# A change to a kernel

A Trainium2 kernel in Tile. Each change is traced through the code before it is run; then its result is given, and at the end why.

## The inputs

From the reference program:

~~~python
D_MODEL = 1024
BATCH = 1
SEQ = 512
DEPTH = 1
GRID_W = 64
CTX_LEN = 256
D_MIX = D_MODEL
D_POOL = D_MIX // 2
POOL_WINDOWS = (2, 4, 8, 16)
POOL_GW = D_POOL // len(POOL_WINDOWS)
D_ATTN = D_MIX - D_POOL
NA_HEADS = 8
NA_HEAD_DIM = D_ATTN // NA_HEADS
NA_KH_MAX = 8
NA_KW = 16
D_IN = D_POOL + 3 * D_ATTN
PEER_HEADS = 8
PEER_NKEYS = 128
PEER_N_EXPERTS = PEER_NKEYS * PEER_NKEYS
PEER_TOPK = 16
PEER_DKEY = 256
PEER_TOKEN_BLOCK = 128
N_MOD = 6
EPS = 1e-6
kernel_name = 'hybrid_pool_natten_peer_dit_layer'
_drawn_inputs = setup_inputs
def setup_inputs(seed: int = 0) -> dict:
    key = jax.random.key(seed)
    ks = jax.random.split(key, 18)
    f32 = jnp.float32
    D = D_MODEL
    def nrm(k, shape, s):
        return jax.random.normal(k, shape, f32) * s
    return {
        'x': nrm(ks[0], (BATCH, SEQ, D), 1.0),
        'c': nrm(ks[1], (BATCH, D), 1.0),
        'ctx': nrm(ks[2], (BATCH, CTX_LEN, D), 1.0),
        'c_ctx': nrm(ks[3], (D,), 1.0),
        'ada_w': nrm(ks[4], (DEPTH, D, N_MOD * D), 0.5 * D ** -0.5),
        'ada_b': nrm(ks[5], (DEPTH, N_MOD * D), 0.01),
        'norm1_g': 1.0 + nrm(ks[6], (DEPTH, D), 0.05),
        'w_in': nrm(ks[7], (DEPTH, D, D_IN), D ** -0.5),
        'pool_w': nrm(ks[8], (DEPTH, len(POOL_WINDOWS), POOL_GW, POOL_GW), POOL_GW ** -0.5),
        'pool_scale': 1.0 + nrm(ks[9], (DEPTH, D_POOL), 0.1),
        'na_rpb': nrm(ks[10], (DEPTH, NA_HEADS, 2 * NA_KH_MAX - 1, 2 * NA_KW - 1), 0.2),
        'w_out': nrm(ks[11], (DEPTH, D_MIX, D), D_MIX ** -0.5),
        'norm2_g': 1.0 + nrm(ks[12], (DEPTH, D), 0.05),
        'peer_wq': nrm(ks[13], (DEPTH, D, PEER_HEADS * PEER_DKEY), D ** -0.5),
        'peer_keys': nrm(ks[14], (DEPTH, PEER_HEADS, 2, PEER_NKEYS, PEER_DKEY // 2), (PEER_DKEY // 2) ** -0.5),
        'peer_u': nrm(ks[15], (DEPTH, PEER_N_EXPERTS, D), D ** -0.5),
        'peer_v': nrm(ks[16], (DEPTH, PEER_N_EXPERTS, D), 0.5),
        'final_g': 1.0 + nrm(ks[17], (D,), 0.05),
    }
def setup_inputs(seed=0):
    import zlib
    import numpy as np
    out = dict(_drawn_inputs(seed))
    spreads = {}
    factors = {'ctx': 2.667, 'ada_b': 4.277, 'norm1_g': 4.156, 'na_rpb': 8.0, 'norm2_g': 2.827}
    for name, (base, spread) in spreads.items():
        noise = np.random.default_rng([zlib.crc32(name.encode()), seed]).standard_normal(out[name].shape)
        drawn = base * np.exp(spread * noise) if base else spread * noise
        out[name] = jnp.asarray(drawn.astype(out[name].dtype))
    for name, factor in factors.items():
        out[name] = (out[name] * factor).astype(out[name].dtype)
    return out
~~~

## The kernel

This version passes the check below. Parts that the changes do not touch are left out, as marked.

~~~python
from contextlib import ExitStack
import concourse.bass as bass
import concourse.tile as tile
from concourse import mybir
F32 = mybir.dt.float32
F32R = mybir.dt.float32r
BF = mybir.dt.bfloat16
F16 = mybir.dt.float16
I32 = mybir.dt.int32
U32 = mybir.dt.uint32
AF = mybir.ActivationFunctionType
OP = mybir.AluOpType
AX = mybir.AxisListType
P = 128
D = 1024
KC = D // P
SEQ = 512
CTX = 256
H = 8
NK = 128
TOPK = 16
EPS = 1e-6
NEG = -1e30
TD = 384
NAHEAD = 48
# ... lines 26 to 31 stand in the diff
NCAND = sum(SIZES)
WINDOWS = (2, 4, 8, 16)
def build(tc, A, out, taps=None):
    nc = tc.nc
    es = ExitStack()
    with es:
        _build(tc, nc, es, A, out, taps or {})
def _build(tc, nc, es, A, out, taps):
    PS = bass.MemoryType.PSUM
    persist = es.enter_context(tc.tile_pool(name="persist", bufs=1))
    stream = es.enter_context(tc.tile_pool(name="stream", bufs=1))
    dram = es.enter_context(tc.tile_pool(name="dram", bufs=1, space=bass.MemoryType.DRAM))
    ps1 = es.enter_context(tc.tile_pool(name="ps1", bufs=2, space=PS))
    def tap(name, ap):
        if name in taps:
            nc.sync.dma_start(taps[name], ap)
    act = nc.scalar.activation
    def mm3(o, lh, ll, rh, rl, start, stop):
        nc.tensor.matmul(o, lh, rh, start=start, stop=False)
        nc.tensor.matmul(o, lh, rl, start=False, stop=False)
        nc.tensor.matmul(o, ll, rh, start=False, stop=stop)
    def split(x, hi, lo):
        act(hi, x, AF.Copy)
        nc.vector.tensor_sub(lo, x, hi.bitcast(F32))
    dma_engines = [nc.sync]
    def load_raw(src, eng=None):
        t = stream.tile([P, KC, 256], F32, tag="raw", name="raw", bufs=3)
        (eng or nc.sync).dma_start(t, src)
        return t
    def load_split(src):
        t = load_raw(src)
        hi = stream.tile([P, KC, 256], F32R, tag="whi", name="whi", bufs=2)
        lo = stream.tile([P, KC, 256], F32R, tag="wlo", name="wlo", bufs=2)
        split(t, hi, lo)
        return hi, lo
    identf = persist.tile([P, P], F32, name="identf")
    nc.sync.dma_start(identf, A["ident"])
    small = persist.tile([P, 128], F32, name="small")
    nc.sync.dma_start(small, A["small"])
    g1T, g2T, psc, adab = small[:, 0:8], small[:, 8:16], small[:, 16:20], small[:, 20:68]
    edge = persist.tile([P, 64], F32, name="edge")
    nc.sync.dma_start(edge, A["edge"])
    mhalf = persist.tile([P, 8], F32, name="mhalf")
    nc.vector.memset(mhalf, -0.5)
    xq = [persist.tile([P, D], F32, name=f"xq{t}") for t in range(4)]
    modT = persist.tile([P, 48, 2], F32, name="modT")
    front = ExitStack()
    fp = front.enter_context(tc.tile_pool(name="front", bufs=1))
    psf = front.enter_context(tc.tile_pool(name="psf", bufs=2, space=PS))
    ccr = fp.tile([P, 16], F32, name="ccr")
    nc.sync.dma_start(ccr, A["cc"])
    cc = fp.tile([P, KC, 2], F32, name="cc")
    ccf = cc.rearrange("p k c -> p (k c)")
    et = fp.tile([P, 16], F32, name="et")
    act(et, ccr, AF.Exp, scale=-1.0)
# ... lines 87 to 103 stand in the diff
    for t in range(2):
        c_ = fp.tile([P, D], F32, tag="cx", name="cx", bufs=2)
        nc.scalar.dma_start(c_, A["ctx"][t * P:(t + 1) * P, :])
        cxt.append(c_)
    am1 = fp.tile([P, KC, 2], F32, name="am1")
    nc.vector.tensor_scalar_add(am1, modT[:, 8:16, :], 1.0)
    nc.vector.tensor_mul(am1, am1, g1T[:, :, None].to_broadcast([P, KC, 2]))
    def rstd_of(x, pool):
        st = pool.tile([P, 2], F32, tag="st", name="st", bufs=4)
        scr = pool.tile([P, D], BF, tag="pool", name="sq", bufs=3)
        act(scr, x, AF.Square, accum_out=st[:, 0:1])
        nc.vector.tensor_scalar(st[:, 1:2], st[:, 0:1], 1.0 / D, EPS, op0=OP.mult, op1=OP.add)
        nc.gpsimd.tensor_tensor(st[:, 0:1], st[:, 1:2], mhalf[:, 0:1], op=OP.pow)
        return st[:, 0:1]
    def norm_T(tiles, a_of, b_of, hi, lo, runs, pool, pst, keep=None):
        n = len(tiles)
        dg = pool.tile([P, 4, P], F32, tag="pr", name="dg", bufs=3)
        for t, x in enumerate(tiles):
            r = rstd_of(x, pool)
            nc.vector.tensor_scalar(dg[:, t, :], identf, r, None, op0=OP.mult)
        for k in range(KC):
            pt = pst.tile([P, 512], F32, tag="T", name="pT")
            for t in range(n):
                nc.tensor.matmul(pt[:, t * P:(t + 1) * P], tiles[t][:, k * P:(k + 1) * P], dg[:, t, :],
                                 start=True, stop=True)
            tmp = pool.tile([P, 512], F32, tag="pr", name="htmp", bufs=3)
            for dst, src in runs:
                act(dst(tmp), src(pt), AF.Identity, bias=b_of(k), scale=a_of(k))
            w = n * P
            nc.vector.tensor_copy(hi[:, k, :w], tmp[:, :w])
# ... lines 134 to 141 stand in the diff
    hlo = persist.tile([P, KC, SEQ], F32R, tag="hlo", name="hlo")
    def edges(t):
        return t.rearrange("p (a c) -> p a c", c=64)[:, ::7, :]
    norm_T(xq, lambda k: am1[:, k, 0:1], lambda k: modT[:, k, 0:1], hhi, hlo,
           [(lambda t: t[:, 64:448], lambda p: p[:, 0:384]),
# ... lines 147 to 158 stand in the diff
        nc.scalar.dma_start(pw, A["pool_w"][g])
        s = fp.tile([P, 528], F32, tag="pool", name="pl", bufs=3)
        nc.vector.tensor_add(s[:, 1:528], x[:, 0:527], x[:, 1:528])
        lo_, hi_ = 1, 528
        step = 1
        while step * 2 < w:
            s2 = fp.tile([P, 528], F32, tag="pool", name="pl", bufs=3)
            a, b = lo_ + step, hi_ - step
            nc.vector.tensor_add(s2[:, a:b], s[:, a - step:b - step], s[:, a + step:b + step])
            s, lo_, hi_, step = s2, a, b, step * 2
        hw = w // 2
        nc.vector.tensor_mul(s[:, 8:8 + hw], s[:, 8:8 + hw], edge[:, g * 16:g * 16 + hw])
        nc.vector.tensor_mul(s[:, 520 - hw:520], s[:, 520 - hw:520], edge[:, g * 16 + 8:g * 16 + 8 + hw])
        po = fp.tile([P, 512], F32, tag="pool", name="po", bufs=3)
        sv = s[:, 8:520].rearrange("p (r c) -> p c r", c=64)
        xv = x[:, 8:520].rearrange("p (r c) -> p c r", c=64)
        pv = po.rearrange("p (c r) -> p c r", r=8)
        for d0, s0, n in ((0, 8, 48), (48, 0, 8), (56, 56, 8)):
            nc.vector.scalar_tensor_tensor(pv[:, d0:d0 + n, :], sv[:, s0:s0 + n, :], 1.0 / w, xv[:, s0:s0 + n, :],
                                           op0=OP.mult, op1=OP.subtract)
        pt = ps1.tile([P, 512], F32, tag="p1", name="pp")
# ... lines 180 to 284 stand in the diff
        for t in range(4):
# ... lines 286 to 292 stand in the diff
            nc.vector.tensor_add(xq[t][:, cs], xq[t][:, cs], tmp[:, :256])
    for t in range(4):
        tap(f"x1_{t}", xq[t])
    hhi = persist.tile([P, KC, SEQ], F32R, tag="hhi", name="h2hi")
    hlo = persist.tile([P, KC, SEQ], F32R, tag="hlo", name="h2lo")
    h2D = persist.tile([P, D], F32, tag="row", name="h2D")
    def keepD(k, tmp):
        pt = psf.tile([P, 512], F32, tag="O", name="pD")
        nc.tensor.transpose(pt[:, 0:P], tmp[:, 384:512], identf)
        act(h2D[:, k * P:(k + 1) * P], pt[:, 0:P], AF.Copy)
    norm_T(xq, lambda k: a2[:, k:k + 1], lambda k: modT[:, 24 + k, 0:1], hhi, hlo,
           [(lambda t: t, lambda p: p)], fp, psf, keepD)
    tap("h2D", h2D)
    front.close()
    late = es.enter_context(tc.tile_pool(name="late", bufs=1))
    w_dram = dram.tile([NTB, P, NK, TW], F32, name="w_dram")
    a_dram = dram.tile([max(NAHEAD // 2, 1), P, 2, TD], F32, name="a_dram")
    useq = {}
    def prod1(i):
        if i % 2 == 0:
            useq[i // 2] = load_split(A["u4"][i // 2])
        whi, wlo = useq[i // 2]
        cs = slice((i % 2) * P, (i % 2) * P + P)
        pt = ps1.tile([P, 512], F32, tag="p1", name="pa")
        for k in range(KC):
            mm3(pt[:, :TD], whi[:, k, cs], wlo[:, k, cs], hhi[:, k, :TD], hlo[:, k, :TD], k == 0, k == KC - 1)
        return pt
    route = ExitStack()
    kp = route.enter_context(tc.tile_pool(name="route", bufs=1))
    psk = route.enter_context(tc.tile_pool(name="psk", bufs=2, space=PS))
    rank = kp.tile([P, 32], F32, name="rank")
    nc.sync.dma_start(rank, A["rank"])
    rankb = kp.tile([P, 2, 16], F16, name="rankb")
    nc.vector.tensor_copy(rankb, rank.rearrange("p (a r) -> p a r", r=16))
    SV = [kp.tile([P, 16, 16], F32, name=f"sv{t}") for t in range(4)]
    SI = [kp.tile([P, 16, 16], U32, name=f"si{t}") for t in range(4)]
    TBS = (3, 0, 1, 2)
    score = ExitStack()
    qp = score.enter_context(tc.tile_pool(name="score", bufs=1))
    for q in range(4):
        qT = []
        for hp in range(4 * q, 4 * q + 4):
            if hp % 2 == 0:
                whi, wlo = load_split(A["wq"][hp // 2])
                kt = qp.tile([P, 2, NK], F32, tag="keys", name="keys", bufs=3)
                nc.scalar.dma_start(kt, A["keys"][:, hp:hp + 2, :])
            pt = ps1.tile([P, 512], F32, tag="p1", name="pq")
            cs = slice((hp % 2) * P, (hp % 2) * P + P)
            for k in range(KC):
                mm3(pt, whi[:, k, cs], wlo[:, k, cs], hhi[:, k, :], hlo[:, k, :], k == 0, k == KC - 1)
            t_ = qp.tile([P, SEQ], F32, tag="qT", name="pqT", bufs=5)
            act(t_, pt, AF.Copy)
            qT.append((t_, kt[:, hp % 2, :]))
        for t in TBS:
            sp = psk.tile([P, 512], F32, tag="S", name="psc")
            for j in range(4):
                nc.tensor.matmul(sp[:, j * P:(j + 1) * P], qT[j][0][:, t * P:(t + 1) * P], qT[j][1],
                                 start=True, stop=True)
            sc = qp.tile([P, 4, NK], F32, tag="sc", name="sc", bufs=2)
            act(sc, sp.rearrange("p (a n) -> p a n", n=NK), AF.Copy)
            for j in range(4):
                hp = 4 * q + j
                nc.vector.max(SV[t][:, hp, 0:8], sc[:, j, :])
                nc.vector.max_index(SI[t][:, hp, 0:8], SV[t][:, hp, 0:8], sc[:, j, :])
                nc.vector.match_replace(sc[:, j, :], SV[t][:, hp, 0:8], sc[:, j, :], -3.4e38)
                nc.vector.max(SV[t][:, hp, 8:16], sc[:, j, :])
# ... lines 359 to 369 stand in the diff
    for t in TBS:
        sv4 = SV[t].rearrange("p (h s) k -> p h s k", s=2)
        cand = wp_.tile([P, H, NCAND], F32, tag="cand", name="cand", bufs=1)
        for a in range(8):
            n = SIZES[a]
            nc.vector.tensor_add(cand[:, :, STARTS[a]:STARTS[a] + n],
                                 sv4[:, :, 0, a:a + 1].to_broadcast([P, H, n]), sv4[:, :, 1, 0:n])
        nc.vector.tensor_add(cand[:, :, STARTS[8]:], sv4[:, :, 0, 8:16],
                             sv4[:, :, 1, 0:1].to_broadcast([P, H, 8]))
        tv = wp_.tile([P, H, 16], F32, tag="tv", name="tv", bufs=2)
        pos = wp_.tile([P, H, 16], U32, tag="pos", name="pos", bufs=2)
        for h in range(H):
            nc.vector.max(tv[:, h, 0:8], cand[:, h, :])
            nc.vector.max_index(pos[:, h, 0:8], tv[:, h, 0:8], cand[:, h, :])
            nc.vector.match_replace(cand[:, h, :], tv[:, h, 0:8], cand[:, h, :], -3.4e38)
            nc.vector.max(tv[:, h, 8:16], cand[:, h, :])
            nc.vector.max_index(pos[:, h, 8:16], tv[:, h, 8:16], cand[:, h, :])
        ge = wp_.tile([P, H, 16], F32, tag="ge", name="ge", bufs=2)
        gs = wp_.tile([P, H], F32, tag="gs", name="gs", bufs=2)
        nc.vector.tensor_sub(ge, tv, tv[:, :, 0:1].to_broadcast([P, H, 16]))
        act(ge, ge, AF.Exp)
        nc.vector.tensor_reduce(gs, ge, AX.X, OP.add)
        nc.vector.reciprocal(gs, gs)
        gate = GD.rearrange("p (h k) -> p h k", k=16) if t == 3 else ge
        nc.vector.tensor_mul(gate, ge, gs[:, :, None].to_broadcast([P, H, 16]))
        sib = wp_.tile([P, H, 2, 16], F16, tag="sib", name="sib", bufs=1)
        nc.vector.tensor_copy(sib.rearrange("p h s k -> p (h s) k"), SI[t])
        dsi = wp_.tile([P, H, 2, 16], F16, tag="dsi", name="dsi", bufs=1)
        nc.vector.tensor_copy(dsi[:, :, :, 0:1], sib[:, :, :, 0:1])
        nc.vector.tensor_sub(dsi[:, :, :, 1:16], sib[:, :, :, 1:16], sib[:, :, :, 0:15])
        posb = wp_.tile([P, H, 16], F16, tag="posb", name="posb", bufs=2)
# ... lines 401 to 407 stand in the diff
                nc.vector.tensor_add(prd[:, :, :, 0:n], prd[:, :, :, 0:n], prd[:, :, :, n:2 * n])
                n //= 2
            nc.vector.tensor_add(dst, prd[:, :, :, 0], prd[:, :, :, 1])
        nc.vector.tensor_tensor(geb, posb[:, :, :, None].to_broadcast(B4),
                                rankb[:, 0, None, None, :].to_broadcast(B4), op=OP.is_ge)
        nc.vector.tensor_mul(prd, geb, dsi[:, :, 0, None, :].to_broadcast(B4))
        iN = wp_.tile([P, H, 16], F32, tag="iN", name="iN", bufs=2)
        tree(iN)
        nc.vector.tensor_mul(prd, geb, rankb[:, 1, None, None, :].to_broadcast(B4))
        bN = wp_.tile([P, H, 16], F16, tag="bN", name="bN", bufs=2)
        tree(bN)
        nc.vector.tensor_sub(bN, posb, bN)
        nc.vector.tensor_tensor(geb, bN[:, :, :, None].to_broadcast(B4),
                                iota[:, None, None, 0:16, 0].to_broadcast(B4), op=OP.is_ge)
        nc.vector.tensor_mul(prd, geb, dsi[:, :, 1, None, :].to_broadcast(B4))
        jN = wp_.tile([P, H, 16], F32, tag="jN", name="jN", bufs=2)
        tree(jN)
        if t == 3:
            nc.vector.scalar_tensor_tensor(ED.rearrange("p (h k) -> p h k", k=16), iN, float(NK), jN,
                                           op0=OP.mult, op1=OP.add)
            tap("eD", ED)
            tap("gD", GD)
            continue
        flat = lambda z: z.rearrange("p h k -> p (h k)")
# ... lines 432 to 446 stand in the diff
    BSH = [P, NK, TB]
    for t in (0, 1, 2):
        sl = slots[t]
        for tw in range(P // TW):
            stg = wp_.tile([P, NK, TW], F32, tag="stg", name="stg", bufs=2)
            for tb in range(TW // TB):
# ... lines 453 to 475 stand in the diff
                    ap_ = late.tile([P, 2, TD], F32, tag="a2", name="apair", bufs=2)
                    for e in range(2):
                        pt = prod1(2 * ahead + e)
                        act(ap_[:, e, :], pt[:, :TD], AF.Gelu)
                    nc.scalar.dma_start(a_dram[ahead], ap_)
                    ahead += 1
            nc.sync.dma_start(w_dram[t * (P // TW) + tw], stg)
    route.close()
    mp = es.enter_context(tc.tile_pool(name="mainp", bufs=1))
    psa = es.enter_context(tc.tile_pool(name="psa", bufs=1, space=PS))
    acc = [[psa.tile([P, 512], F32, name=f"acc{t}_{c}") for c in range(2)] for t in range(TD // P)]
    accD = mp.tile([P, D], F32, name="accD")
    nc.vector.memset(accD, 0.0)
    dots = persist.tile([P, P], F32, name="dots")
    wD = persist.tile([P, P], F32, name="wD")
    NS = P
    def gath(src, s):
        r = mp.tile([P, D], F32, tag="gr", name="gr", bufs=4)
        nc.gpsimd.indirect_dma_start(out=r, out_offset=None, in_=src,
                                     in_offset=bass.IndirectOffsetOnAxis(ap=ED[:, s:s + 1], axis=0))
        return r
    def gather_u(s):
        r = gath(A["u"], s)
        j = mp.tile([P, D], BF, tag="junk", name="junk", bufs=1)
        nc.vector.scalar_tensor_tensor(j, r, 1.0, h2D, op0=OP.mult, op1=OP.mult, accum_out=dots[:, s:s + 1])
        if s % 16 == 15:
            c = slice(s - 15, s + 1)
            act(wD[:, c], dots[:, c], AF.Gelu)
            nc.vector.tensor_mul(wD[:, c], wD[:, c], GD[:, c])
    def gather_v(s):
        r = gath(A["v"], s)
        nc.vector.scalar_tensor_tensor(accD, r, wD[:, s:s + 1], accD, op0=OP.mult, op1=OP.add)
    gu = gv = 0
    wt = apair = vr = None
    for i in range(NK):
# ... lines 511 to 513 left out
        if i % 2 == 0:
            vr = mp.tile([P, 2, D], F32, tag="vraw", name="vraw", bufs=2)
            nc.sync.dma_start(vr, A["v"][i * P:(i + 2) * P, :].rearrange("(a p) d -> p a d", p=P))
# ... lines 517 to 521 left out
        else:
            pt = prod1(i)
            a = mp.tile([P, TD], F32, tag="a1", name="a1", bufs=2)
            act(a, pt[:, :TD], AF.Gelu)
# ... lines 526 to 531 left out
        vh = mp.tile([P, D], F32R, tag="vh", name="vh", bufs=2)
        vl = mp.tile([P, D], F32R, tag="vl", name="vl", bufs=2)
        split(vr[:, i % 2, :], vh, vl)
        first, last = i == 0, i == NK - 1
        for t in range(TD // P):
            ts_ = slice(t * P, (t + 1) * P)
            for c in range(2):
                cs = slice(c * 512, (c + 1) * 512)
                mm3(acc[t][c], wah[:, ts_], wal[:, ts_], vh[:, cs], vl[:, cs], first, last)
        while gu < NS and gu * (NK - 8) < (i + 1) * NS:
            gather_u(gu)
            gu += 1
        while gv < gu - 15 - (gu % 16 != 0) * 0 and gv < (gu // 16) * 16 and gv * NK < (i + 1) * NS:
            gather_v(gv)
            gv += 1
    while gu < NS:
        gather_u(gu)
        gu += 1
    while gv < NS:
        gather_v(gv)
        gv += 1
    fgrow = mp.tile([P, 2, D], F32, tag="vraw", name="fgrow", bufs=2)[:, 0, :]
    nc.sync.dma_start(fgrow, bass.AP(tensor=A["fg"].tensor, offset=A["fg"].offset, ap=[[0, P], [1, D]]))
    for t in (3, 0, 1, 2):
        y = mp.tile([P, D], F32, tag="gr", name="y", bufs=4)
        if t == 3:
            nc.vector.tensor_mul(y, accD, g2row)
        else:
            for c in range(2):
                cs = slice(c * 512, (c + 1) * 512)
                nc.vector.tensor_mul(y[:, cs], acc[t][c], g2row[:, cs])
        nc.vector.tensor_add(y, y, xq[t])
        o = mp.tile([P, D], F32, tag="gr", name="o", bufs=4)
        r = rstd_of(y, mp)
        nc.vector.scalar_tensor_tensor(o, y, r, fgrow, op0=OP.mult, op1=OP.mult)
        nc.sync.dma_start(out[t * P:(t + 1) * P, :], o)
def _orders():
    import numpy as np
    tp = np.concatenate([np.arange(64, 448), np.arange(0, 64), np.arange(448, 512)])
    col, row = tp // 8, tp % 8
    return row * 64 + col
def _layout(inp):
# ... lines 574 to 577 left out
    def cols(w, g):
        return w.reshape(KC, P, -1, g).transpose(2, 1, 0, 3)
    def colv(v):
        return v.reshape(-1, P).T
    ql = np.arange(P)[:, None]
    kl = np.arange(256)[None, :]
    rpb = n["na_rpb"][0]
    dr = kl % 8 - ql % 8 + 7
    bias = np.full((H, 2, P, 256), NEG, f)
    dc = kl // 8 - ql // 8
    ok = (dc >= 0) & (dc < 16)
    qi, ki = np.nonzero(ok)
    bias[:, 0, qi, ki] = rpb[:, dr[qi, ki], (dc - 8 + 15)[qi, ki]]
    qc = np.where(ql < 64, ql // 8, 56 + (ql - 64) // 8)
    kc = np.where(kl < 128, kl // 8, 48 + (kl - 128) // 8)
    ok = (ql < 64) == (kl < 128)
    qi, ki = np.nonzero(ok)
    bias[:, 1, qi, ki] = rpb[:, dr[qi, ki], (kc - qc + 15)[qi, ki]]
    edge = np.ones((4, 16), f)
    for g, w in enumerate(WINDOWS):
        for t in range(w // 2):
            edge[g, t] = w / (t + w // 2)
            p = SEQ - w // 2 + t
            edge[g, 8 + t] = w / (SEQ - (p - w // 2))
    rank = np.zeros((2, 16), f)
    rank[0] = STARTS
    rank[1, 1:] = SIZES[:-1]
    small = np.zeros((P, 128), f)
    small[:, 0:8] = colv(n["norm1_g"][0])
    small[:, 8:16] = colv(n["norm2_g"][0])
    small[:, 16:20] = colv(n["pool_scale"][0])
    small[:, 20:68] = colv(n["ada_b"][0])
    cc = np.stack([colv(n["c"][0]), colv(n["c_ctx"])], axis=2).reshape(P, 16)
    a = {
        "x": n["x"][0][perm],
        "ctx": n["ctx"][0],
        "cc": cc,
        "small": small,
# ... lines 616 to 622 stand in the diff
        "pool_w": n["pool_w"][0],
        "bias": bias,
        "keys": n["peer_keys"][0].reshape(16, NK, P).transpose(2, 0, 1),
        "u4": n["peer_u"][0].reshape(NK // 2, 256, KC, P).transpose(0, 3, 2, 1),
        "u": n["peer_u"][0],
        "v": n["peer_v"][0],
        "fg": n["final_g"].reshape(1, D),
    }
    return {k: np.ascontiguousarray(v) for k, v in a.items()}, perm
def make(arrays, taps=()):
    import concourse.bacc as _bacc
    nc = _bacc.Bacc("TRN2", target_bir_lowering=False, num_devices=1)
    A = {k: nc.dram_tensor("in_" + k, v.shape, mybir.dt.from_np(v.dtype), kind="ExternalInput").ap()
         for k, v in arrays.items()}
    out = nc.dram_tensor("out_0", (SEQ, D), F32, kind="ExternalOutput").ap()
    T = {k: nc.dram_tensor(k, s, dt, kind="ExternalOutput").ap() for k, s, dt in taps}
    with tile.TileContext(nc) as tc:
        build(tc, A, out, T)
    return nc
def kernel(**inputs):
    import numpy as np
    from concourse.bass_utils import run_bass_kernel_spmd as _run
    arrays, perm = _layout(inputs)
    nc = make(arrays)
    r = _run(nc, [{"in_" + k: v for k, v in arrays.items()}], core_ids=[0])
    got = r.results[0]["out_0"]
    res = np.empty((1, SEQ, D), np.float32)
    res[0, perm] = got
    return res
~~~

## The check

Each version is built for the chip and then run in the instruction-level simulator with its race detector on. The run must end, and the outputs must be finite and agree with the reference within bounds. A version can fail by a data race, a semaphore race, a deadlock, NaN or inf, wrong values, a read of memory that it has not written, or a refusal by the build. The simulator fills memory that was never written with NaN and refuses most reads of bytes that still belong to an earlier tile. Tile gives a tile its slot at its first write; tiles of one tag take their slots in the order in which the code first writes them, while other ready work may be reordered; a deadlock over slots is found when the kernel is built.

## Change 1, to the kernel above

~~~diff
--- before.py
+++ after.py
@@ -26,6 +26,7 @@
 TW = 32
 NTB = TD // TW
 TB = 16
+GSCALE = 32768.0
 WCH = 4
 SIZES = [16 // (a + 1) for a in range(16)]
 STARTS = [sum(SIZES[:a]) for a in range(16)]
@@ -87,17 +88,56 @@
     nc.vector.tensor_scalar_add(et, et, 1.0)
     nc.vector.reciprocal(et, et)
     nc.vector.tensor_mul(ccf, ccr, et)
-    def ada(gs):
-        for g in gs:
-            w = load_raw(A["ada"][g])
-            pt = ps1.tile([P, 512], F32, tag="p1", name="pada")
+    ones = persist.tile([P, P], F32, name="ones")
+    nc.vector.memset(ones, 1.0)
+    def load_ada(c, kp):
+        t = stream.tile([P, 2, D], F32, tag="raw", name="awr", bufs=3)
+        nc.sync.dma_start(t, A["ada"][c, kp])
+        return t
+    def ada_pe(c):
+        pts = [ps1.tile([P, 512], F32, tag="p1", name="pada") for _ in range(2)]
+        for kp in range(4):
+            w = load_ada(c, kp)
             for j in range(2):
-                for k in range(KC):
-                    nc.tensor.matmul(pt[:, 2 * j:2 * j + 2], w[:, k, j * P:(j + 1) * P], cc[:, k, :],
+                k = 2 * kp + j
+                for n in range(2):
+                    nc.tensor.matmul(pts[n][0:2, :], cc[:, k, :], w[:, j, n * 512:(n + 1) * 512],
                                      start=k == 0, stop=k == KC - 1)
-            nc.vector.tensor_add(modT[:, 2 * g:2 * g + 2, :], pt[:, 0:4].rearrange("p (a c) -> p a c", c=2),
-                                 adab[:, 2 * g:2 * g + 2][:, :, None].to_broadcast([P, 2, 2]))
-    ada(range(0, 8))
+        rows = [fp.tile([2, 512], F32, tag="pr", name="arow", bufs=3) for _ in range(2)]
+        for n in range(2):
+            act(rows[n], pts[n][0:2, :], AF.Copy)
+        pt = psf.tile([P, 512], F32, tag="O", name="pada2")
+        for k in range(KC):
+            nc.tensor.transpose(pt[:, 2 * k:2 * k + 2], rows[k // 4][:, (k % 4) * P:(k % 4 + 1) * P], identf[0:2, 0:2])
+        nc.vector.tensor_add(modT[:, 8 * c:8 * c + 8, :], pt[:, 0:16].rearrange("p (a c) -> p a c", c=2),
+                             adab[:, 8 * c:8 * c + 8][:, :, None].to_broadcast([P, 8, 2]))
+    def ada_dve(c, pool, tag, bufs):
+        acc = pool.tile([P, D], F32, tag=tag, name="aacc", bufs=bufs)
+        for kp in range(4):
+            w = load_ada(c, kp)
+            for j in range(2):
+                k = 2 * kp + j
+                if k == 0:
+                    nc.vector.tensor_scalar(acc, w[:, j, :], cc[:, k, 0:1], None, op0=OP.mult)
+                else:
+                    nc.vector.scalar_tensor_tensor(acc, w[:, j, :], cc[:, k, 0:1], acc, op0=OP.mult, op1=OP.add)
+        return acc
+    def ada_col(c, acc):
+        pt = ps1.tile([P, 512], F32, tag="p1", name="pcol")
+        for k in range(KC):
+            nc.tensor.matmul(pt[:, k:k + 1], acc[:, k * P:(k + 1) * P], ones[:, 0:1], start=True, stop=True)
+        nc.vector.tensor_add(modT[:, 8 * c:8 * c + 8, 0], pt[:, 0:8], adab[:, 8 * c:8 * c + 8])
+    def ada_row(c, acc, row, pool):
+        for n in range(2):
+            b = pool.tile([1, 512], F32, tag="pr", name="brow", bufs=3 if pool is fp else 1)
+            hs = slice(n * 512, (n + 1) * 512)
+            nc.scalar.dma_start(b, A["ada_b"][c:c + 1, hs])
+            nc.vector.tensor_add(acc[0:1, hs], acc[0:1, hs], b)
+            pt = ps1.tile([P, 512], F32, tag="p1", name="prow")
+            nc.tensor.matmul(pt, ones, acc[:, n * 512:(n + 1) * 512], start=True, stop=True)
+            act(row[:, n * 512:(n + 1) * 512], pt, AF.Copy)
+    ada_pe(0)
+    ada_pe(1)
     for t in range(4):
         nc.scalar.dma_start(xq[t], A["x"][t * P:(t + 1) * P, :])
     cxt = []
@@ -134,8 +174,8 @@
             nc.vector.tensor_sub(lo[:, k, :w], tmp[:, :w], hi[:, k, :w].bitcast(F32))
             if keep is not None:
                 keep(k, tmp)
-    chi = fp.tile([P, KC, CTX], F32R, tag="m8", name="chi", bufs=4)
-    clo = fp.tile([P, KC, CTX], F32R, tag="m8", name="clo", bufs=4)
+    chi = fp.tile([P, KC, CTX], F32R, tag="m8", name="chi", bufs=2)
+    clo = fp.tile([P, KC, CTX], F32R, tag="m8", name="clo", bufs=2)
     norm_T(cxt, lambda k: am1[:, k, 1:2], lambda k: modT[:, k, 1:2], chi, clo,
            [(lambda t: t[:, :CTX], lambda p: p[:, :CTX])], fp, psf)
     hhi = persist.tile([P, KC, SEQ], F32R, tag="hhi", name="hhi")
@@ -147,12 +187,49 @@
             (edges, lambda p: p[:, 384:512].rearrange("p (a c) -> p a c", c=64))], fp, psf)
     VN = [fp.tile([P, 512], F32, name=f"vn{t}") for t in range(6)]
     KT = [fp.tile([P, SEQ + CTX], F32, name=f"kT{j}") for j in range(4)]
-    QT = [fp.tile([P, SEQ], F32, name=f"qT{j}") for j in range(4)]
-    mixh, mixl = [None, None], [None, None]
-    def mix_tiles(i):
-        mixh[i] = fp.tile([P, 4, SEQ], F32R, tag="m8", name="mixh", bufs=4)
-        mixl[i] = fp.tile([P, 4, SEQ], F32R, tag="m8", name="mixl", bufs=4)
-    mix_tiles(0)
+    QZ = [fp.tile([P, 2, SEQ], F32, name=f"qz{j}") for j in range(4)]
+    for j in range(4):
+        nc.vector.memset(QZ[j][64:128, 0, :], 0.0)
+        nc.vector.memset(QZ[j][0:64, 1, :], 0.0)
+    xps = []
+    for g in (4, 5, 6, 7, 2, 3, 0, 1):
+        whi, wlo = load_split(A["w_in"][g])
+        sec, half = divmod(g, 2)
+        if sec == 3:
+            for t in range(6):
+                pt = psf.tile([P, 512], F32, tag="S", name="pz")
+                sh, sl = (hhi, hlo) if t < 4 else (chi, clo)
+                c0 = (t if t < 4 else t - 4) * P
+                for k in range(KC):
+                    mm3(pt[:, :256], sh[:, k, c0:c0 + P], sl[:, k, c0:c0 + P], whi[:, k, :], wlo[:, k, :],
+                        k == 0, k == KC - 1)
+                act(VN[t][:, half * 256:half * 256 + 256], pt[:, :256], AF.Copy)
+            continue
+        for j in range(2):
+            jj = half * 2 + j
+            cs = slice(j * P, (j + 1) * P)
+            pt = psf.tile([P, 512], F32, tag="S", name="pz")
+            for k in range(KC):
+                mm3(pt, whi[:, k, cs], wlo[:, k, cs], hhi[:, k, :], hlo[:, k, :], k == 0, k == KC - 1)
+            if sec == 2:
+                act(KT[jj][:, :SEQ], pt, AF.Copy)
+                pc = psf.tile([P, 512], F32, tag="O", name="pz2")
+                for k in range(KC):
+                    mm3(pc[:, :CTX], whi[:, k, cs], wlo[:, k, cs], chi[:, k, :], clo[:, k, :], k == 0, k == KC - 1)
+                act(KT[jj][:, SEQ:], pc[:, :CTX], AF.Copy)
+            elif sec == 1:
+                for e in range(2):
+                    r = slice(e * 64, e * 64 + 64)
+                    act(QZ[jj][r, e, 0:384], pt[r, 64:448], AF.Copy, scale=0.125)
+                    act(QZ[jj][r, e, 384:512].rearrange("p (a c) -> p a c", c=64), edges(pt[r, :]), AF.Copy, scale=0.125)
+            else:
+                xp = fp.tile([P, 528], F32, tag="xp", name="xp", bufs=4)
+                nc.vector.memset(xp[:, 0:8], 0.0)
+                nc.vector.memset(xp[:, 520:528], 0.0)
+                act(xp[:, 8:520].rearrange("p (r c) -> p r c", c=64), pt.rearrange("p (c r) -> p r c", r=8), AF.Copy)
+                xps.append(xp)
+    mixh = persist.tile([P, KC, SEQ], F32R, tag="hhi", name="mixh")
+    mixl = persist.tile([P, KC, SEQ], F32R, tag="hlo", name="mixl")
     def pooling(g, x):
         w = WINDOWS[g]
         pw = fp.tile([P, P], F32, tag="pw", name="pw", bufs=2)
@@ -180,105 +257,81 @@
         nc.tensor.matmul(pt, pw, po, start=True, stop=True)
         ps_ = fp.tile([P, 512], F32, tag="pool", name="psd", bufs=3)
         act(ps_, pt, AF.Copy, scale=psc[:, g:g + 1])
-        nc.vector.tensor_copy(mixh[0][:, g, :], ps_)
-        nc.vector.tensor_sub(mixl[0][:, g, :], ps_, mixh[0][:, g, :].bitcast(F32))
-    for g in (4, 5, 6, 7, 2, 3, 0, 1):
-        whi, wlo = load_split(A["w_in"][g])
-        sec, half = divmod(g, 2)
-        if sec == 3:
-            for t in range(6):
-                pt = psf.tile([P, 512], F32, tag="S", name="pz")
-                sh, sl = (hhi, hlo) if t < 4 else (chi, clo)
-                c0 = (t if t < 4 else t - 4) * P
-                for k in range(KC):
-                    mm3(pt[:, :256], sh[:, k, c0:c0 + P], sl[:, k, c0:c0 + P], whi[:, k, :], wlo[:, k, :],
-                        k == 0, k == KC - 1)
-                act(VN[t][:, half * 256:half * 256 + 256], pt[:, :256], AF.Copy)
-            continue
-        for j in range(2):
-            jj = half * 2 + j
-            cs = slice(j * P, (j + 1) * P)
-            pt = psf.tile([P, 512], F32, tag="S", name="pz")
-            for k in range(KC):
-                mm3(pt, whi[:, k, cs], wlo[:, k, cs], hhi[:, k, :], hlo[:, k, :], k == 0, k == KC - 1)
-            if sec == 2:
-                act(KT[jj][:, :SEQ], pt, AF.Copy)
-                pc = psf.tile([P, 512], F32, tag="O", name="pz2")
-                for k in range(KC):
-                    mm3(pc[:, :CTX], whi[:, k, cs], wlo[:, k, cs], chi[:, k, :], clo[:, k, :], k == 0, k == KC - 1)
-                act(KT[jj][:, SEQ:], pc[:, :CTX], AF.Copy)
-            elif sec == 1:
-                act(QT[jj][:, 0:384], pt[:, 64:448], AF.Copy, scale=0.125)
-                act(QT[jj][:, 384:512].rearrange("p (a c) -> p a c", c=64), edges(pt), AF.Copy, scale=0.125)
-            else:
-                xp = fp.tile([P, 528], F32, tag="xp", name="xp", bufs=2)
-                nc.vector.memset(xp[:, 0:8], 0.0)
-                nc.vector.memset(xp[:, 520:528], 0.0)
-                act(xp[:, 8:520].rearrange("p (r c) -> p r c", c=64), pt.rearrange("p (c r) -> p r c", r=8), AF.Copy)
-                pooling(jj, xp)
-    ada(range(8, 24))
+        nc.vector.tensor_copy(mixh[:, g, :], ps_)
+        nc.vector.tensor_sub(mixl[:, g, :], ps_, mixh[:, g, :].bitcast(F32))
+    for g in range(4):
+        pooling(g, xps[g])
+    g1row = persist.tile([P, D], F32, tag="row", name="g1row")
+    ada_row(2, ada_dve(2, fp, "m8", 2), g1row, fp)
+    ada_col(3, ada_dve(3, fp, "m8", 2))
+    ada_col(4, ada_dve(4, fp, "m8", 2))
     a2 = persist.tile([P, KC], F32, name="a2")
     nc.vector.tensor_scalar_add(a2, modT[:, 32:40, 0], 1.0)
     nc.vector.tensor_mul(a2, a2, g2T)
-    def row_bcast(base, row):
-        for q in range(2):
-            pt = ps1.tile([P, 512], F32, tag="p1", name="prow")
-            for j in range(4):
-                nc.tensor.transpose(pt[:, j * P:(j + 1) * P],
-                                    modT[:, base + q * 4 + j, 0:1].to_broadcast([P, P]), identf)
-            act(row[:, q * 512:(q + 1) * 512], pt, AF.Copy)
-    g1row = persist.tile([P, D], F32, tag="row", name="g1row")
-    row_bcast(16, g1row)
     btile = []
     for i in range(2):
         b = fp.tile([P, 3, 256], F32, name=f"bt{i}")
         nc.vector.memset(b[:, 1, :], 0.0)
         btile.append(b)
-    att2 = [fp.tile([P, 2, 512], F32, tag="cx", name=f"att{t}", bufs=2) for t in range(2)]
-    att = [att2[t // 2][:, t % 2, :] for t in range(4)]
-    for h in range(H):
-        bt = btile[h % 2]
-        nc.scalar.dma_start(bt[:, ::2, :], A["bias"][h].rearrange("b p n -> p b n"))
-        hp = slice((h % 2) * 64, (h % 2) * 64 + 64)
-        kt, qt = KT[h // 2], QT[h // 2]
-        hd = slice(h * 64, (h + 1) * 64)
-        for b in range(4):
-            sp = psf.tile([P, 512], F32, tag="S", name="ps")
-            qs = qt[hp, b * P:(b + 1) * P]
-            if b < 3:
-                nc.tensor.matmul(sp[:, 0:256], qs, kt[hp, b * P:b * P + 256], start=True, stop=True)
-                kb = [b, b + 1, 4, 5]
-                co = 256
-            else:
-                nc.tensor.matmul(sp[:, 256:384], qs, kt[hp, 0:P], start=True, stop=True)
-                nc.tensor.matmul(sp[:, 384:512], qs, kt[hp, 384:512], start=True, stop=True)
-                kb = [4, 5, 0, 3]
-                co = 0
-            nc.tensor.matmul(sp[:, co:co + 256], qs, kt[hp, SEQ:SEQ + CTX], start=True, stop=True)
-            pr = fp.tile([P, 512], F32, tag="pr", name="pr", bufs=3)
-            st = fp.tile([P, 4], F32, tag="ast", name="ast", bufs=6)
-            bias_ap = bt[:, b // 3:b // 3 + 2, :].rearrange("p a n -> p (a n)")
-            nc.vector.tensor_tensor_reduce(pr, sp, bias_ap, op0=OP.add, op1=OP.max, scale=1.0,
-                                           scalar=-3.0e38, accum_out=st[:, 0:1])
-            nc.vector.tensor_scalar(st[:, 1:2], st[:, 0:1], -1.0, None, op0=OP.mult)
-            act(pr, pr, AF.Exp, bias=st[:, 1:2], accum_out=st[:, 2:3])
-            nc.vector.reciprocal(st[:, 3:4], st[:, 2:3])
-            tp = psf.tile([P, 512], F32, tag="T", name="tp")
-            for j in range(4):
-                nc.tensor.transpose(tp[:, j * P:(j + 1) * P], pr[:, j * P:(j + 1) * P], identf)
-            pT = fp.tile([P, 528], F32, tag="pool", name="pT", bufs=3)[:, :512]
-            nc.vector.tensor_copy(pT, tp) if b % 2 else act(pT, tp, AF.Copy)
-            op = psf.tile([P, 512], F32, tag="O", name="op")
-            for j in range(4):
-                nc.tensor.matmul(op[:, 0:64], pT[:, j * P:(j + 1) * P], VN[kb[j]][:, hd], start=j == 0, stop=j == 3)
-            nc.vector.tensor_scalar(att[b][:, hd], op[:, 0:64], st[:, 3:4], None, op0=OP.mult)
-    mix_tiles(1)
-    for j in range(4):
+    bts = {}
+    def scores(h, b):
+        kt, qs = KT[h // 2], QZ[h // 2][:, h % 2, b * P:(b + 1) * P]
+        if b == 0:
+            bts[h] = btile[h % 2]
+            nc.scalar.dma_start(bts[h][:, ::2, :], A["bias"][h].rearrange("b p n -> p b n"))
+        bt = bts[h]
+        sp = psf.tile([P, 512], F32, tag="S", name="ps")
+        if b < 3:
+            nc.tensor.matmul(sp[:, 0:256], qs, kt[:, b * P:b * P + 256], start=True, stop=True)
+            nc.tensor.matmul(sp[:, 256:512], qs, kt[:, SEQ:SEQ + CTX], start=True, stop=True)
+            kb = [b, b + 1, 4, 5]
+        else:
+            nc.tensor.matmul(sp[:, 0:256], qs, kt[:, SEQ:SEQ + CTX], start=True, stop=True)
+            nc.tensor.matmul(sp[:, 256:384], qs, kt[:, 0:P], start=True, stop=True)
+            nc.tensor.matmul(sp[:, 384:512], qs, kt[:, 384:512], start=True, stop=True)
+            kb = [4, 5, 0, 3]
+        pr = fp.tile([P, 512], F32, tag="pr", name="pr", bufs=3)
+        st = fp.tile([P, 4], F32, tag="ast", name="ast", bufs=6)
+        bias_ap = bt[:, b // 3:b // 3 + 2, :].rearrange("p a n -> p (a n)")
+        nc.vector.tensor_tensor_reduce(pr, sp, bias_ap, op0=OP.add, op1=OP.max, scale=1.0,
+                                       scalar=-3.0e38, accum_out=st[:, 0:1])
+        nc.vector.tensor_scalar(st[:, 1:2], st[:, 0:1], -1.0, None, op0=OP.mult)
+        act(pr, pr, AF.Exp, bias=st[:, 1:2], accum_out=st[:, 2:3])
+        nc.vector.reciprocal(st[:, 3:4], st[:, 2:3])
+        nc.vector.tensor_scalar(pr, pr, st[:, 3:4], None, op0=OP.mult)
+        return h, b, pr, kb
+    def turn(h, b, pr, kb):
         tp = psf.tile([P, 512], F32, tag="T", name="tp")
-        for b in range(4):
-            nc.tensor.transpose(tp[:, b * P:(b + 1) * P], att[b][:, j * P:(j + 1) * P], identf)
-        act(mixh[1][:, j, :], tp, AF.Copy)
-        nc.vector.tensor_sub(mixl[1][:, j, :], tp, mixh[1][:, j, :].bitcast(F32))
+        for j in range(4):
+            nc.tensor.transpose(tp[:, j * P:(j + 1) * P], pr[:, j * P:(j + 1) * P], identf)
+        pT = fp.tile([P, 528], F32, tag="pool", name="pT", bufs=3)[:, :512]
+        nc.vector.tensor_copy(pT, tp) if b % 2 else act(pT, tp, AF.Copy)
+        return h, b, pT, kb
+    ops = {}
+    def values(h, b, pT, kb):
+        if h % 2 == 0 and b == 0:
+            ops[h // 2] = psf.tile([P, 512], F32, tag="O", name="op")
+        op = ops[h // 2]
+        e = (h % 2) * 64
+        for j in range(4):
+            nc.tensor.matmul(op[e:e + 64, b * P:(b + 1) * P], VN[kb[j]][:, h * 64:(h + 1) * 64],
+                             pT[:, j * P:(j + 1) * P], start=j == 0, stop=j == 3)
+        if h % 2 == 1 and b == 3:
+            k = 4 + h // 2
+            act(mixh[:, k, :], op, AF.Copy)
+            nc.vector.tensor_sub(mixl[:, k, :], op, mixh[:, k, :].bitcast(F32))
+    q1, q2 = [], []
+    for n in range(4 * H + 3):
+        if n < 4 * H:
+            q1.append(scores(n // 4, n % 4))
+        if n >= 1 and q1 and (len(q1) > 2 or n >= 4 * H):
+            q2.append(turn(*q1.pop(0)))
+        if len(q2) > 1 or (n >= 4 * H and q2):
+            values(*q2.pop(0))
+    while q1:
+        q2.append(turn(*q1.pop(0)))
+    while q2:
+        values(*q2.pop(0))
     for g in range(4):
         whi, wlo = load_split(A["w_out"][g])
         cs = slice(g * 256, (g + 1) * 256)
@@ -286,7 +339,7 @@
             ts_ = slice(t * P, (t + 1) * P)
             pt = psf.tile([P, 512], F32, tag="S", name="po")
             for k in range(KC):
-                mm3(pt[:, :256], mixh[k // 4][:, k % 4, ts_], mixl[k // 4][:, k % 4, ts_],
+                mm3(pt[:, :256], mixh[:, k, ts_], mixl[:, k, ts_],
                     whi[:, k, :], wlo[:, k, :], k == 0, k == KC - 1)
             tmp = fp.tile([P, 512], F32, tag="pr", name="otmp", bufs=3)
             nc.vector.tensor_mul(tmp[:, :256], pt[:, :256], g1row[:, cs])
@@ -359,11 +412,11 @@
                 nc.vector.max_index(SI[t][:, hp, 8:16], SV[t][:, hp, 8:16], sc[:, j, :])
     score.close()
     wp_ = route.enter_context(tc.tile_pool(name="wbuild", bufs=1))
-    iota = wp_.tile([P, NK, TB], BF, name="iota")
+    iota = wp_.tile([P, NK, TB], F16, name="iota")
     nc.gpsimd.iota(iota, pattern=[[1, NK], [0, TB]], base=0, channel_multiplier=0,
                    allow_small_or_imprecise_dtypes=True)
     g2row = late.tile([P, D], F32, name="g2row")
-    row_bcast(40, g2row)
+    ada_row(5, ada_dve(5, wp_, "stg", 2), g2row, wp_)
     ED = persist.tile([P, P], I32, name="eD")
     GD = persist.tile([P, P], F32, name="gD")
     slots = {}
@@ -401,7 +454,7 @@
         nc.vector.tensor_copy(posb, pos)
         B4 = [P, H, 16, 16]
         geb = wp_.tile(B4, F16, tag="ohi", name="geb", bufs=1)
-        prd = wp_.tile(B4, F16, tag="G", name="prd", bufs=4)
+        prd = wp_.tile(B4, F16, tag="G", name="prd", bufs=3)
         def tree(dst):
             n = 8
             while n > 1:
@@ -432,15 +485,12 @@
         tp = psk.tile([P, 512], F32, tag="S", name="ptr")
         for j, z in enumerate((iN, jN, gate)):
             nc.tensor.transpose(tp[:, j * P:(j + 1) * P], flat(z), identf)
-        sl = kp.tile([P, 5, P], BF, name=f"sl{t}")
+        sl = kp.tile([P, 4, P], F16, name=f"sl{t}")
         act(sl[:, 0:2, :], tp[:, 0:256].rearrange("p (a n) -> p a n", n=P), AF.Copy)
         gT = wp_.tile([P, P], F32, tag="gT", name="gT", bufs=2)
-        act(gT, tp[:, 256:384], AF.Copy)
+        act(gT, tp[:, 256:384], AF.Copy, scale=GSCALE)
         nc.vector.tensor_copy(sl[:, 2, :], gT)
-        nc.vector.tensor_sub(gT, gT, sl[:, 2, :])
-        nc.vector.tensor_copy(sl[:, 3, :], gT)
-        nc.vector.tensor_sub(gT, gT, sl[:, 3, :])
-        nc.vector.tensor_copy(sl[:, 4, :], gT)
+        nc.vector.tensor_sub(sl[:, 3, :], gT, sl[:, 2, :])
         slots[t] = sl
     nb = 0
     ahead = 0
@@ -453,23 +503,23 @@
                 c0 = tw * TW + tb * TB
                 def bc(m):
                     return sl[:, m, None, c0:c0 + TB].to_broadcast(BSH)
-                ohi = wp_.tile(BSH, BF, tag="ohi", name="ohi", bufs=1)
-                ohj = wp_.tile(BSH, BF, tag="ohj", name="ohj", bufs=2)
+                ohi = wp_.tile(BSH, F16, tag="ohi", name="ohi", bufs=1)
+                ohj = wp_.tile(BSH, F16, tag="ohj", name="ohj", bufs=2)
                 nc.vector.tensor_tensor(ohi, iota, bc(0), op=OP.is_equal)
                 nc.vector.tensor_tensor(ohj, iota, bc(1), op=OP.is_equal)
                 G = []
-                for m in range(3):
-                    gm = wp_.tile(BSH, BF, tag="G", name="gm", bufs=4)
+                for m in range(2):
+                    gm = wp_.tile(BSH, F16, tag="G", name="gm", bufs=3)
                     nc.vector.tensor_mul(gm, ohi, bc(2 + m))
                     G.append(gm)
                 for q in range(TB // 4):
                     wp = psk.tile([P, 4, P], F32, tag="W", name="wp", bufs=4)
                     for x in range(4):
-                        for m in range(3):
+                        for m in range(2):
                             nc.tensor.matmul(wp[:, x, :], ohj[:, :, q * 4 + x], G[m][:, :, q * 4 + x],
-                                             start=m == 0, stop=m == 2)
+                                             start=m == 0, stop=m == 1)
                     o0 = tb * TB + q * 4
-                    act(stg[:, :, o0:o0 + 4], wp.rearrange("p t i -> p i t"), AF.Copy)
+                    act(stg[:, :, o0:o0 + 4], wp.rearrange("p t i -> p i t"), AF.Copy, scale=1.0 / GSCALE)
                 nb += 1
                 want = NAHEAD * nb // (TD // TB) // 2
                 while ahead < want:
@@ -616,7 +666,8 @@
         "edge": np.broadcast_to(edge.reshape(1, 64), (P, 64)),
         "rank": np.broadcast_to(rank.reshape(1, 32), (P, 32)),
         "ident": np.eye(P, dtype=f),
-        "ada": cols(n["ada_w"][0], 256),
+        "ada": n["ada_w"][0].reshape(4, 2, P, 6, D).transpose(3, 0, 2, 1, 4),
+        "ada_b": n["ada_b"][0].reshape(6, D),
         "w_in": cols(n["w_in"][0], 256),
         "w_out": cols(n["w_out"][0], 256),
         "wq": cols(n["peer_wq"][0], 256),
~~~

### Trace

1. Hunks in order.
- `GSCALE = 32768.0` added.
- `ada` replaced by `ada_pe`, `ada_dve`, `ada_col`, `ada_row`; new `ones`; tags "raw", "p1", "pr", "O".
- `chi`/`clo` tag "m8" goes from 4 to 2 bufs.
- `QT` becomes zero-padded `QZ` [P,2,512]; the w_in loop moves up; "xp" gets 4 bufs; `mixh`/`mixl` move to persist tags "hhi"/"hlo".
- Pooling runs after the loop; `g1row`, modT 24:40 come from the DVE path; attention becomes `scores`/`turn`/`values`, pipelined, output transposed in "O".
- w_out reads `mixh[:, k, ts_]`.
- `iota` F16; `g2row` by `ada_row(5, ...)` in `wp_`, tags "stg", "pr".
- `prd` tag "G" 3 bufs.
- `sl` F16 [P,4,P], gate scaled by GSCALE, split in two.
- One-hots F16, two G terms, `scale=1.0 / GSCALE`.
- Host: "ada" relaid, "ada_b" added.

2. Layout. ada_w row = kp·256 + j·128 + p, so reshape(4,2,P,6,D).transpose(3,0,2,1,4) gives [c,kp,p,j,d]; `A["ada"][c, kp]` is [P,2,D], k = 2kp+j, matching `colv` for `cc[:, k, :]`. 8 KiB per partition equals the other "raw" shape [P,8,256] F32.

3. `ada_pe`. lhsT `cc[:, k, :]` is K=128, M=2; out `pts[n][0:2, :]`, N=512. Two groups are open together, but in two "p1" tiles (bufs=2), so two banks. `rows` take 2 of 3 "pr" slots. Transpose of [2,128] with `identf[0:2, 0:2]` gives fp32 [128,2] at columns 2k; chunk k = rows[k//4], (k%4)·128, correct. Nothing accumulates there. c=0,1 fill modT 0:16, both columns, which `am1` and the first two `norm_T` read.

4. Who writes the rest of modT? `ada_col(3)` writes `modT[:, 24:32, 0]`, `ada_col(4)` 32:40 column 0. Readers: `modT[:, 24 + k, 0:1]`, `modT[:, 32:40, 0]`. Ranges 16:24 and 40:48 were read only by the removed `row_bcast`. In `ada_col`, acc[p,d] = Σ_k w·c, and the matmul with `ones[:, 0:1]` sums over p; eight single matmuls with N=1, each start and stop. `ada_row` adds the bias to partition 0 of acc, both inputs starting at partition 0, then `ones`.T @ acc broadcasts the column sums: bias counted once.

5. "m8" with 2 bufs: `chi`, `clo` (8 KiB) last read in g=4..7; `aacc` (4 KiB) is first written after the loop. c=2,3,4 rotate, each consumer issued right after its producer. `cc` is read by `ada_dve(5, ...)`: `cc = fp.tile([P, KC, 2], F32, name="cc")` lives in `fp`.

6. Does `cc` still exist when `ada_dve(5, wp_, "stg", 2)` runs? `fp = front.enter_context(tc.tile_pool(name="front", bufs=1))`, and `front.close()` stands right after `tap("h2D", h2D)`. The call `ada_row(5, ada_dve(5, wp_, "stg", 2), g2row, wp_)` comes after `score.close()`, far later. Inside it, `nc.vector.tensor_scalar(acc, w[:, j, :], cc[:, k, 0:1], None, op0=OP.mult)` reads `cc` for k=0, and the `scalar_tensor_tensor` for k=1..7. The old code ran `ada(range(8, 24))` inside the front and `row_bcast(40, g2row)` read only `modT` and `identf`, both persist. So the change adds eight reads of a tile whose pool has been closed. After the close, `late`, `kp`, `qp`, `wp_` take that space: `rank`, `SV`, `SI`, keys, `qT` are written there. Either the builder rejects an access to a tile of a closed pool while tracing, or the tile's release is stretched / the bytes are reused and the read finds another tile's data. No line re-creates `cc` in a live pool. The Trainium skill does not say how a closed pool's tile is treated. Pool space is handed back at close, so a release for `cc` is due there; an access after it is an error on every schedule.

7. Persist tags with one slot. "hhi": `hhi` last read in g=0,1 of the w_in loop; `mixh` first written in `pooling` after it; `h2hi` first written in the last `norm_T`, after w_out reads `mixh`. Reads of `hhi` never depend on `mixh`. "row": `g1row` then `h2D`, as before. No cycle. "xp": four tiles, four slots.

8. Attention slots. n=0,1,2 issue scores; at n=2 q1 has 3, first `turn`. At n=3 scores needs a fourth "pr", freed by turn(0), already issued; 3 bufs suffice. "S" tiles are released by the `tensor_tensor_reduce`. `values` starts at n=3 (q2=2); "pool" holds at most 2 live pT of 3. At n=32,33,34 q1 (2 left) drains and q2 drains one per trip: n=32 turn, values; n=33 turn, values; n=34 values of the last. `btile[h % 2]` reload for h+2 follows reads of h as WAR tracked by Tile.

9. `values` PSUM groups. Output `op[e:e+64, b*P:(b+1)*P]`, lhsT VN [128 keys,64], rhs pT [128 keys,128 queries]. The Trainium skill, PSUM — Partial Sum Buffer, warns that a start clears the bits of the bank on the written quadrants; each 4-matmul group closes before the next start, and data stay. e=64 is a legal column tile, same row tile. All 128×512 are written before the copy at h odd, b=3. Head layout: k=4+h//2, partition (h%2)·64+d, equal to the old transpose. `QZ`: e=0 data in rows 0:64, zero in 64:128; e=1 the reverse; K=128 product equals the old 64-row one. Bias for b=3: `bt[:, 1:3]` zero on ctx columns 0:256, matches. `pr` normalised before transpose.

10. FP16 gate. gate ≤ 1, ×32768 ≤ 32768 < 65504. hi+lo hold about 22 bits; indices ≤127 exact. "G" 3 bufs: two `gm` per trip, `prd` one. "stg" bufs=2 agrees; "pr" in `wp_` one buf, `b` consumed before next load.

11. Space. `QZ` adds 8 KiB, "xp" about 4 KiB, "m8" drops 16 KiB: front shrinks. `wp_` gains 2 KiB "pr", loses a "G" slot.

12. Weighing. Index, slot and PSUM checks close. The one fault is `cc[:, k, 0:1]` read in `ada_dve(5, ...)` after `front.close()`. It is present on every schedule. If the builder checks tile use against the pool's life, the build refuses first; otherwise the simulator meets a read of bytes reassigned to a later tile. The access is traced after the pool's exit, which is when the builder has the tile marked released, so a refusal at build is forecast, with the stale read as second possibility.

Verdict before the run: the build refuses it (chance of passing: 6 in 100).

### Result

The version deadlocked.

~~~text
DeadlockException: Deadlock detected!
Tile pq_2749 (needed by I-2750, InstMatmult from kernel.py::51) is waiting for a slot of tag 'p1' of pool 'ps1' (bufs=2); all of that tag's slots are held by pq_2687, pq_2714.
Tile whi_2975 (needed by I-2977, InstActivation from kernel.py::55) is waiting for a slot of tag 'whi' (without tag= or offset=, a tile's tag is its name) of pool 'stream' (bufs=2); all of that tag's slots are held by whi_2743, whi_2913.
Tile raw_3375 (needed by I-3376, InstDMACopy from kernel.py::60) is waiting for a slot of tag 'raw' (without tag= or offset=, a tile's tag is its name) of pool 'stream' (bufs=3); all of that tag's slots are held by raw_2973, raw_3143, raw_3205.
If the tiles on a line above must be live at the same time, raise bufs= for their tag or give some of them another tag.
  line 697, in kernel: nc = make(arrays)
  line 690, in make: with tile.TileContext(nc) as tc:
~~~

## Trying a fix

Step 6 found it. `cc` stays unreleased, so tiles placed over the closed front likely wait for it. Then `pq_2687` and `pq_2714` are not drained, `pq_2749`, `whi_2975` and `raw_3375` stall, and the "awr" loads behind `raw_3375` never feed the last reads. `cc` needs a live pool.

~~~diff
--- before.py
+++ after.py
@@ -82,5 +82,5 @@
     ccr = fp.tile([P, 16], F32, name="ccr")
     nc.sync.dma_start(ccr, A["cc"])
-    cc = fp.tile([P, KC, 2], F32, name="cc")
+    cc = persist.tile([P, KC, 2], F32, name="cc")
     ccf = cc.rearrange("p k c -> p (k c)")
     et = fp.tile([P, 16], F32, name="et")
~~~

With `cc` in `persist`, nothing placed after `front.close()` waits for its reads, so the query copies can drain "p1" and the loads can reach the "awr" tiles. `ones`, `adab` and `modT` are persistent already, and `acc` and `b` of the late call live in `wp_`. `cc` adds 64 bytes per partition to every phase; a space total with no slack, or a value fault in the reordered attention that the deadlock hid, remains the risk. Chance of passing: 85 in 100.

The patched version passed the check.

The run confirms that the build orders the program and that the check passes with `cc` in `persist`; it does not confirm which tiles lay over the closed front, and the patched version was not run on a chip. The patch cures the fault, adds no order and gives up only 64 bytes per partition after the front. While the front is open the total is unchanged, since `cc` only moves from `fp` to `persist`; the words "to every phase" above are too wide. The printed lines show no second read of a closed pool's tile.

## Why change 1 failed

The rule that decides is Tile's: a tile's release depends on all its accessors, also on one traced after its pool has closed, and space is not handed on before that release. Before the change `row_bcast(40, g2row)` read only `modT` and `identf`, both in `persist`, so no access to the front stood behind the score loop.

On a chip. The build stops while the instructions are being ordered, so no program exists and nothing reaches a chip.

The trace in hindsight. Step 6 found the faulty read but misjudged its effect. It listed "the tile's release is stretched", merged that with the stale-read case and closed on "a release for `cc` is due there; an access after it is an error on every schedule". Step 12 added "the builder has the tile marked released". The build accepted the read and waited, so neither the refusal of the access nor the stale read that step 12 forecast took place.

Following the stretched branch needed mostly printed lines: `load_ada` uses tag "raw" with `bufs=3`, behind the `load_split(A["wq"][hp // 2])` loads, and those drain through "whi", "p1" and the query tiles of `qp`. Step 6 itself named `qT` as written in the freed space. No step ran these tags through the score loop, so step 12's "Index, slot and PSUM checks close" is false for the slots.

The counts in steps 8 to 11 hold on recount. The patched version passed, so the check found no second fault behind the first.

To carry over. When a change adds a read of a tile after its pool's `close()`, take the release as waiting for that read. Then check whether anything that the read waits for, such as its other inputs, its output tile or the slots of shared tags, depends on a tile placed in the closed pool's space; if so, expect a deadlock at build.
